# A change to a kernel

A Trainium2 kernel in raw Bass. Each change is traced through the code before it is run; then its result is given, and at the end why.

## The inputs

From the reference program:

~~~python
D_MODEL = 1024
BATCH = 1
SEQ = 256
DEPTH = 2
N_Q_HEADS = 8
N_KV_HEADS = 2
HEAD_DIM = 128
Q_GROUP = N_Q_HEADS // N_KV_HEADS
ATTN_WIDTH = N_Q_HEADS * HEAD_DIM
KV_WIDTH = N_KV_HEADS * HEAD_DIM
ROPE_AXIS_DIM = HEAD_DIM // 2
ROPE_THETA = 10000.0
GRID_W = 64
Q_BLOCK = 128
LRU_WIDTH = D_MODEL
LRU_BLOCKS = 8
LRU_BLOCK_W = LRU_WIDTH // LRU_BLOCKS
CONV_WIDTH = 4
CONV_PAD_LEFT = 2
CONV_PAD_RIGHT = 1
LRU_C = 8.0
N_BRANCHES = 2
IN_WIDTH = ATTN_WIDTH + 2 * KV_WIDTH + 2 * LRU_WIDTH + N_BRANCHES * D_MODEL
D_FF = 2816
N_EXPERTS = 8
TOP_K = 2
EXPERT_FF = 3584
N_DENSE = (DEPTH + 1) // 2
N_MOE = DEPTH // 2
N_MOD = 6
NORM_EPS = 1e-6
MEM_LEN = 256
MLA_HEADS = 6
MLA_NOPE = 64
MLA_ROPE = 32
MLA_V = 64
MLA_Q_RANK = 256
MLA_KV_RANK = 128
DIFF_HEADS = 6
DIFF_HD = 32
MOBA_HEADS = 4
MOBA_HD = 64
MOBA_BLOCK = 256
MOBA_TOPK = 3
MOBA_Q_CHUNK = 32
CROSS_HEADS = 4
CROSS_HD = D_MODEL // CROSS_HEADS
D_FF_2 = 4 * D_MODEL
EPS = 1e-6
NEG = -1e30
C_Q = MLA_Q_RANK
def setup_inputs(seed=0):
    out = dict(first_inputs(seed))
    for name, value in second_inputs(seed + 1).items():
        if name != "x":
            out[name + "_2"] = value
    return out
def setup_inputs(seed=0):
    import zlib
    import numpy as np
    out = dict(_drawn_inputs(seed))
    spreads = {}
    factors = {'q_norm_gain': 7.28,
     'k_norm_gain': 8.0,
     'lru_b_a': 8.0,
     'lru_b_x': 7.102,
     'router_b': 5.774,
     'attn_norm_2': 3.421,
     'mla_q_norm_2': 8.0,
     'mla_kv_norm_2': 8.0,
     'diff_lambda_q1_2': 3.888,
     'diff_lambda_k1_2': 8.0,
     'diff_sub_norm_2': 5.497,
     'cross_norm_2': 8.0,
     'mem_norm_2': 8.0,
     'final_norm_2': 2.878}
    for name, (base, spread) in spreads.items():
        noise = np.random.default_rng([zlib.crc32(name.encode()), seed]).standard_normal(out[name].shape)
        drawn = base * np.exp(spread * noise) if base else spread * noise
        out[name] = __import__('jax').numpy.asarray(drawn.astype(out[name].dtype))
    for name, factor in factors.items():
        out[name] = (out[name] * factor).astype(out[name].dtype)
    return out
~~~

## The kernel

This version passes the check below. Parts that the changes do not touch are left out, as marked.

~~~python
from contextlib import ExitStack
import math
import numpy as np
import concourse.bass as bass
from concourse import mybir
F32 = mybir.dt.float32
F32R = mybir.dt.float32r
I32 = mybir.dt.int32
ACT = mybir.ActivationFunctionType
ALU = mybir.AluOpType
X = mybir.AxisListType.X
P = 128
T = 256
TT = T // P
D = 1024
# ... lines 16 to 24 left out
FF, EXPERTS, EFF = 2816, 8, 3584
# ... lines 26 to 28 left out
EXTRA = TOP_K * T // (P + 1)
TURNS = EXPERTS + EXTRA
# ... lines 31 to 45 left out
RING_A, RING_B, RING_MIX = 5, 7, 4
GROUPS = EFF // 512
# ... lines 48 to 104 left out
    (name, c), half = MIX_ITEMS[n // 2], n % 2
# ... lines 106 to 110 left out
def ffn_steps():
    steps = []
    for j in range(FT + 2):
        if j < FT:
            steps.append(("in", j))
        if j >= 3 and j % 2:
            steps.append(("out", (j - 3) // 2))
    return steps
def expert_slots():
    order = []
    for g in range(GROUPS):
        order += [("gate", g), ("up", g)]
        if g:
            order.append(("down", g - 1))
    return order + [("down", GROUPS - 1)]
def expert_events():
# ... lines 127 to 134 stand in the diff
            events.append(("turn", GROUPS - 1))
        if (what, g, half) == ("down", TURN_AT - 1, 1):
            events.append(("back",))
    return events
def head_and_tail():
    events = expert_events()
    cut = events.index(("piece", 3 * 2 * GROUPS - 5, "up", GROUPS - 1, 1)) + 1
    return events[:cut], events[cut:]
def piece_key(what, g, half):
    return ("moe_" + what if half else "moe_" + what + "_first", g)
# ... lines 145 to 147 left out
def fill_at(s):
    if s < 6:
        return s // 2 + 1, s % 2, 2
    if s in VALUE_STEPS:
        i = VALUE_STEPS.index(s)
# ... lines 153 to 160 left out
class Tiles:
    def __init__(self):
        self.value, self.who, self.nth, self.bank, self.rotation = {}, {}, {}, {}, []
# ... lines 164 to 291 left out
    def experts(self):
# ... lines 293 to 295 left out
        for e in range(TURNS):
# ... lines 297 to 301 left out
        for half in range(2):
            self.add(("no_gather", half), "acc")
        self.expert_part(tail, TURNS - 1)
        for i in range(2 * TT):
            self.add(("last_scatter", i), "dve")
    def expert_part(self, events, e):
        for kind, *at in events:
# ... lines 309 to 317 stand in the diff
                self.add(("back", e), "acc")
    def transposes(self, name, l):
# ... lines 320 to 336 left out
    def add(self, key, who):
        self.value[key] = len(self.value) + 1
        self.who[key] = who
        if who != "acc":
            self.bank[key] = len(self.rotation)
            self.rotation.append(key)
            self.count[who] += 1
            self.nth[key] = self.count[who]
# ... lines 345 to 413 left out
        self.first_half, self.slot, self.ready, self.before = [], [], [], []
# ... lines 415 to 441 left out
        self.at = {key: n for n, key in enumerate(self.items)}
# ... lines 443 to 448 left out
        for half in range(2):
            self.add((name, l, c, half), mix_done_key(l, MIX_AT[name, c] + half))
    def add(self, key, last_read):
        self.items.append(key)
        self.last_read.append(last_read)
# ... lines 454 to 457 left out
    grid_w, theta, half = 64, 10000.0, HD // 4
# ... lines 459 to 465 left out
    half = ROPE // 2
    f = np.float32
    return np.power(f(10000.0), -np.arange(half, dtype=f) / f(half)).astype(f).reshape(1, half)
def program(nc, I, out):
    plan, stream = Tiles(), Stream()
    with ExitStack() as ctx:
        sems = {}
        def sem(name):
            if name not in sems:
                sems[name] = ctx.enter_context(nc.semaphore(name))
            return sems[name]
# ... lines 477 to 480 left out
        assert arena_cols % (4 * HALF_LINE) == HALF_LINE
        ring_mem = ctx.enter_context(nc.sbuf_tensor("ring", [P, RING_A, SLOT], F32))
# ... lines 483 to 489 stand in the diff
            def cut(self, *shape):
                n = int(np.prod(shape))
                v = arena[:, self.pos:self.pos + n]
                self.pos += n
                assert self.pos <= self.end, "the arena is full"
                if len(shape) == 1:
                    return v
                names = "abcd"[:len(shape)]
                return v.rearrange(f"p ({' '.join(names)}) -> p {' '.join(names)}",
                                   **dict(zip(names, shape)))
# ... lines 500 to 566 left out
        mix_hi_early, mix_hi_late = rounded("mix_hi_early", sg_at, 2048), rounded("mix_hi_late", pp_at + HALF_LINE, 2048)
        hT_hi, hT_lo = rounded("hT_hi", sg_at + 2048 + 3 * HALF_LINE, KD, T), rounded("hT_lo", TT * D, KD, T)
        merged_hi, merged_lo = rounded("merged_hi", sg_at + 2048 + 3 * HALF_LINE, KD, T), rounded("merged_lo", TT * D, KD, T)
        attn_hi, attn_lo = rounded("attn_hi", lru_at + SLOT + KD * T, KD, T), rounded("attn_lo", qT_at, KD, T)
        lru_hi = rounded("lru_hi", lru_at + SLOT, KD, T)
        lru_lo = rounded("lru_lo", gx_at, KD, T)
        mod_row = Region(TT * D, KD * T).cut(4, 512)
        tmp1 = Region(xc_at + D, D).cut(2, 512)
        blank = Region(gx_at, D).cut(D)
# ... lines 576 to 579 left out
        hidden_split_moe = rounded("hidden_split_moe", free_at + 2 * HALF_LINE, 2, 512)
        xn_moe = expert.cut(TT, D)
        rows_moe = xn_moe[:, 0]
        to_slots = Region(rope1_at, TT * P).cut(TT, P)
        to_tokens_at = expert.pos
        to_tokens = expert.cut(T)
        slot_index = expert.cut(P)
        y_at = expert.pos
        y_slots = expert.cut(D)
        weighted = Region(y_at, TT * P).cut(TT, P)
        y_hi_at = expert.pos
        expert.cut(512)
        route_at = expert.pos
        silu_moe, hidden_moe = expert.cut(512), expert.cut(512)
        hi_at = expert.pos
        expert.cut(HI_BUFFERS * 2048 + HALF_LINE)
        y_hi, y_lo = rounded("y_hi", y_hi_at, 512), rounded("y_lo", y_at, 2, 512)
        last_y_hi = rounded("last_y_hi", route_at, 2, 512)
        to_tokens_hot = rounded("to_tokens_hot", to_tokens_at, T)
        slot_weight = sums[:, 0, 0:1]
        weights_hi = rounded("weights_hi", hi_at + HALF_LINE, HI_BUFFERS, 2048)
        ring_rest = nc.alloc_sbuf_tensor_at("ring_rest", [P, RING_A, SLOT], F32R,
                                            offset=ring_offset)
        late_rest = rounded("late_rest", late_at, 2, SLOT)
        xg_hi, xg_lo = rounded("xg_hi", TT * D, KD, P), rounded("xg_lo", TT * D + KD * P, KD, P)
        xg = Region(TT * D + KD * P, KD * P).cut(KD, P)
        before_me, all_ones = (Region(y_at + i * P, P).cut(P) for i in range(2))
        gain_row = Region(TT * D, D).cut(D)
        rpp = Region(y_at + 2 * TT * P, 512)
        rw = rpp.cut(KD, EXPERTS)
        rb = rpp.cut(EXPERTS)
        comb = Region(small_at, 22).cut(TT, TURNS)
        place = Region(small_at + 22, 24).cut(TT, TURNS + 1)
# ... lines 613 to 621 left out
        row_sum, row_index = rpp.cut(2 * TT), rsm_at.cut(2 * TT).bitcast(I32)
# ... lines 623 to 710 left out
        ready = [sem(f"slot{h // 2}_{h % 2}_landed") for h in range(2 * RING_B)]
        pe_done = sem("pe_done")
        emptied = {"act": sem("act_emptied"), "dve": sem("dve_emptied")}
        acc_emptied = sem("acc_emptied")
# ... lines 715 to 718 left out
        def bank(key):
            return ps[:, 4 + plan.bank[key] % 4, :]
        def acc(t, c):
            return ps[:, 2 * t + c, :]
        def wait_emptied(eng, key):
            eng.wait_ge(emptied[plan.who[key]], plan.nth[key])
# ... lines 725 to 822 left out
        def step_at(key_of, e, back=0):
            return (value[key_of(1)] - (1 + back) * turn_steps) + e * turn_steps
# ... lines 825 to 830 left out
        def piece_slot(p):
            what, g, half = moe_pieces[p]
            return stream.at["moe", what, 0, g]
        def piece_cols(mem, p):
            what, g, half = moe_pieces[p]
# ... lines 836 to 882 left out
        def _(sp):
            for t in range(TT):
                sp.dma_start(x[:, t], I["x"][0, t * P:(t + 1) * P, :]).then_inc(sem(f"x_landed_{t}"), 16)
            def load(n):
                if stream.items[n][0] == "hold":
                    return
                if stream.before[n]:
                    sp.wait_ge(pe_done, max(value[stream.last_read[b]] for b in stream.before[n]))
                for dst, src in source(stream.items[n]):
                    sp.dma_start(dst, src).then_inc(ready[stream.first_half[n]], 16)
            for n in range(stream.before_experts):
                load(n)
            per_turn = 3 * GROUPS
            slot_per_turn = 16 * per_turn // RING_B
            def load_turn(turn, expert, first):
                for i in range(per_turn):
                    n = stream.before_experts + i
                    s = stream.slot[n]
                    if not first:
                        before = stream.last_read[stream.before[n + per_turn][-1]]
# ... lines 903 to 911 stand in the diff
                        sp.wait_ge(sem("lru_dir_done"), 2 * L)
                        sp.wait_ge(sem("xn_ready"), 3 * 2 * L)
                    what, g = expert_slots()[i]
                    dst, src = expert_source(what, expert, g, slot_mem(s))
                    sp.dma_start(dst, src).then_inc(ready[2 * s], 16)
            def skip_turn(e):
                for n in range(stream.before_experts + per_turn - RING_B, stream.before_experts + per_turn):
# ... lines 919 to 924 stand in the diff
            extra = extra_turns(sp)
            with sp.Fori(EXPERTS, TURNS) as e:
                with sp.If(extra - e > -EXPERTS):
                    load_turn(e, expert_of_turn(sp, e), False)
                with sp.Else():
                    skip_turn(e)
            sp.wait_ge(pe_done, value["moe_up", TURNS - 1, GROUPS - 1])
            sp.dma_start(gain_row, I["final_gain"].rearrange("(o n) -> o n", o=1).partition_broadcast(P))\
                .then_inc(sem("final_gain_landed"), 16)
            for n in range(stream.before_experts + TURNS * per_turn, len(stream.items)):
                load(n)
            for t in range(TT):
                sp.wait_ge(sem("out_ready"), t + 1)
                sp.dma_start(out[0, t * P:(t + 1) * P, :], x[:, t]).then_inc(sem("out_stored"), 16)
            sp.wait_ge(sem("out_stored"), 16 * TT)
        @block.gpsimd
        def _(pool):
# ... lines 942 to 946 left out
            def load(dst, src, name):
                pool.dma_start(dst, src).then_inc(sem(name), 16)
# ... lines 949 to 957 left out
            for i, name in enumerate(("rope_cos", "rope_sin")):
                load(rope1[:, i], I[name].rearrange("(t p) f -> p t f", p=P), "rope1_landed")
            for l in range(L):
                if l:
                    pool.wait_ge(sem("x_part_ready"), 4 * 2)
                load(gains1[:, 0], wide(I["q_norm_gain"][l]), "gains_landed")
                load(gains1[:, 1], wide(I["k_norm_gain"][l]), "gains_landed")
                for i, v in enumerate((2, 5)):
                    load(gb[0:1, i], I["b_mod"][l:l + 1, v * D:(v + 1) * D], "gates_landed")
                if l == 0:
                    pool.wait_ge(pe_done, value["yl", 0, 3])
# ... lines 969 to 974 stand in the diff
            pool.iota(slot_index.bitcast(I32), pattern=[[1, P]], base=0, channel_multiplier=0)\
                .then_inc(sem("route_constants"), 1)
            pool.memset(all_ones, 1.0).then_inc(sem("route_constants"), 1)
# ... lines 978 to 988 stand in the diff
            load(posk_i, I["positions_2"].partition_broadcast(P), "setup2_landed")
            for t in range(TT):
                load(posq_i[:, t:t + 1], I["positions_2"][:, t * P:(t + 1) * P].rearrange("o p -> p o"),
                     "setup2_landed")
            load(inv_freq, I["inv_freq"].partition_broadcast(P), "setup2_landed")
            for l in range(L):
                for i, name in enumerate(("diff_lambda_q1_2", "diff_lambda_k1_2",
                                          "diff_lambda_q2_2", "diff_lambda_k2_2")):
                    load(lams[:, l, i], wide(I[name][l]), "setup2_landed")
# ... lines 998 to 1008 left out
            load(gain_row2, wide(I["final_norm_2"]), "final_norm_landed")
        @block.tensor
        def _(pe):
            freed_seen = {}
            def open_bank(key):
                n = plan.bank[key]
                if n >= 4:
                    before = plan.rotation[n - 4]
                    who, nth = plan.who[before], plan.nth[before]
                    if freed_seen.get(who, 0) < nth:
                        pe.wait_ge(emptied[who], nth)
# ... lines 1020 to 1039 left out
            def turn(name, l, src, sem_name, before):
# ... lines 1041 to 1118 left out
            def mix_out(l, act):
                if acc_uses[0]:
                    pe.wait_ge(acc_emptied, acc_uses[0])
# ... lines 1122 to 1178 left out
            def product_acc_2(l, n, act, order, split):
                pe.wait_ge(acc_emptied, acc_uses[0])
# ... lines 1181 to 1322 left out
            for l in range(L):
                if l:
                    keep_busy(open_bank(("tr1", l, 0)), 8)
                    turn("tr1", l, xn, "xn_ready", 3 * 2 * l)
                    pe.wait_ge(acc_emptied, acc_uses[0])
# ... lines 1328 to 1383 left out
                pe.wait_ge(acc_emptied, acc_uses[0])
                keep_busy(acc(0, 0), 3 if l else 12)
                hT_ready("tr2", l)
                def down(w, act, m, first, last):
# ... lines 1388 to 1392 left out
                if l == 0:
                    for n, (kind, j) in enumerate(steps_ffn):
# ... lines 1395 to 1407 left out
                        else:
                            if j == 0:
                                pe.wait_ge(acc_emptied, acc_uses[0])
# ... lines 1411 to 1450 left out
            def open_at(key_of, e):
                before = plan.rotation[plan.bank[key_of(1)] - 4]
                who = plan.who[before]
                pe.wait_ge(emptied[who], (plan.nth[before] - turn_empties[who]) + e * turn_empties[who])
                return bank(key_of(1))
            def scatter(b, t, c, y_part):
                hot = to_tokens_hot[:, t * P:(t + 1) * P]
                pe.matmul(b, hot, y_part, start=True, stop=False)
                done(pe.matmul(b, hot, y_lo[:, c], start=False, stop=True))
# ... lines 1460 to 1468 left out
            def expert_part(events, e, back=0):
# ... lines 1470 to 1482 left out
                def down(p, g):
                    half = moe_pieces[p][2]
                    pe.wait_ge(sem("moe_rest_ready"), of_turn_at(p + 1, n_pieces, e, back))
                    if g == 0 and half == 0:
                        pe.wait_ge(acc_emptied, base_acc + 1 + e)
                    if g < GROUPS - 1:
                        if half == 0:
                            pe.wait_ge(sem("hidden_moe_ready"), of_turn_at(g + 1, GROUPS + 1, e, back))
                    else:
                        pe.wait_ge(sem("hidden_moe_ready"), of_turn_at(g + 1 + half, GROUPS + 1, e, back))
                    hi = weights_hi[:, p % HI_BUFFERS].rearrange("p (m n) -> p m n", m=2)
                    lo = piece_cols(rest_mem(stream.slot[piece_slot(p)]), p).rearrange("p (m n) -> p m n", m=2)
                    for m in range(2):
                        at = (2 * half + m) * P
                        for q, (w, sx) in enumerate([(hi, 0), (lo, 0), (hi, 1)]):
                            for c in range(2):
                                mm = pe.matmul(acc(0, c), hidden_split_moe[:, sx, at:at + P],
                                               w[:, m, c * 512:(c + 1) * 512],
                                               start=(g == 0 and half == 0 and m == 0 and q == 0),
                                               stop=(g == GROUPS - 1 and half == 1 and m == 1 and q == 2))
                    done(mm)
                for kind, *at in events:
                    if kind == "piece":
                        p, what, g, half = at
                        if what == "down":
                            down(p, g)
                        else:
# ... lines 1510 to 1522 stand in the diff
                        for m in range(4):
                            mm = pe.transpose(acc(1, 1)[:, m * P:(m + 1) * P], hidden_moe[:, m * P:(m + 1) * P], ident)
                        done(mm)
                    else:
                        pe.wait_ge(sem("weighted_ready"), 1 + e)
                        for t in range(TT):
                            mm = pe.transpose(acc(1, 0)[:, t * P:(t + 1) * P], weighted[:, t], ident)
                        done(mm)
            def expert_turn(e):
                pe.wait_ge(sem("slot_rows_landed"), 16 * e)
                for half in range(2):
                    b = open_at(lambda i: ("gather", i, half), e)
                    for i in range(4):
                        k = 4 * half + i
                        mm = pe.transpose(b[:, i * P:(i + 1) * P], rows_moe[:, k * P:(k + 1) * P], ident)
# ... lines 1538 to 1540 left out
            def skipped(e):
                pe.wait_ge(pe_done, (value["moe_up", 0, GROUPS - 1] - turn_steps) + e * turn_steps)
                pe.sem_inc(pe_done, turn_steps)
# ... lines 1544 to 1547 left out
            for j in range(4):
                wait_emptied(pe, plan.rotation[plan.bank["first_gather", 0] + 1 - j])
# ... lines 1550 to 1552 left out
            pe.wait_ge(pe_done, value["moe_up", TURNS - 1, GROUPS - 1])
            pe.sem_inc(pe_done, 2)
            expert_part(moe_tail, TURNS, 1)
            freed_seen["dve"] = plan.nth["moe_up", TURNS - 1, 0]
            freed_seen["act"] = plan.nth["moe_gate", TURNS - 1, 0]
            keep_busy(open_bank(("last_scatter", 0)), 8)
# ... lines 1559 to 1565 stand in the diff
            for l in range(L):
                if l == 0:
                    keep_busy(open_bank(("tr3", l, 0)), 20)
                turn("tr3", l, xn2, "xn2_ready", 3 * 3 * l)
# ... lines 1570 to 1612 left out
                pe.wait_ge(acc_emptied, acc_uses[0])
# ... lines 1614 to 1675 left out
                pe.wait_ge(acc_emptied, acc_uses[0])
# ... lines 1677 to 1718 left out
        def _(act):
# ... lines 1720 to 1725 left out
            def empty(ins, key):
                taken[0] += 1
                assert plan.who[key] == "act" and plan.nth[key] == taken[0], key
                ins.then_inc(emptied["act"], 1)
# ... lines 1730 to 1781 left out
            def copy_memory(l, step):
                key = memory_steps(l)[step]
                act.wait_ge(pe_done, value[key])
                if key[0] == "ck":
                    dst = ckT[:, 2 * key[2]:2 * key[2] + 2].rearrange("p i n -> p (i n)")
                else:
                    dst = cv[:, key[3], 0:512]
                f(dst, ps[:, step % 4, :], ACT.Copy).then_inc(sem("memory_copied"), 1)
# ... lines 1790 to 1832 left out
            def load(dst, src, name):
                act.dma_start(dst, src).then_inc(sem(name), 16)
# ... lines 1835 to 1870 left out
            for l in range(L):
# ... lines 1872 to 1915 left out
                act.wait_ge(emptied["act"], taken[0])
# ... lines 1917 to 1932 left out
                act.wait_ge(emptied["act"], taken[0])
# ... lines 1934 to 1938 left out
                def lru_gates(d):
# ... lines 1940 to 1947 left out
                    act.wait_ge(emptied["act"], taken[0])
# ... lines 1949 to 1970 left out
                    f(merged_hi[:, 2 * j:2 * j + 2], hT[:, 2 * j:2 * j + 2], ACT.Copy)\
                        .then_inc(sem("merged_rounded"), 1)
# ... lines 1973 to 1979 stand in the diff
                lru_gates(0)
                act.wait_ge(sem("xc_ready"), KD * (l + 1))
# ... lines 1982 to 2043 left out
                def round_hidden(j):
                    act.wait_ge(emptied["dve"], plan.nth["ffn", j])
# ... lines 2046 to 2054 left out
                else:
# ... lines 2056 to 2067 left out
                    for n, (kind, j) in enumerate(steps_ffn):
                        if n + 2 < len(steps_ffn):
                            round_weights(n + 2)
                        if kind == "in":
                            b = full(act, ("ffn", j))
                            if j >= 4:
                                act.wait_ge(emptied["dve"], plan.nth["ffn", j - 4])
# ... lines 2075 to 2077 left out
                            if j == FT - 1:
                                round_hidden(j)
# ... lines 2080 to 2087 stand in the diff
                for k in range(4):
                    ins = f(xg[:, k], b[:, k * P:(k + 1) * P], ACT.Identity,
                            scale=scale[:, k:k + 1], bias=shift[:, k:k + 1])
                ins.then_inc(emptied["act"], 1)
# ... lines 2092 to 2102 left out
            def round_last_hidden(e, half):
                if half == 0:
                    act.wait_ge(pe_done, step_at(lambda i: ("moe_T", i, GROUPS - 1), e, 1))
                else:
                    act.wait_ge(pe_done, step_at(lambda i: ("moe_down", i, GROUPS - 2), e, 1))
                    act.wait_ge(sem("hidden_moe_ready"), of_turn_at(GROUPS, GROUPS + 1, e, 1))
                f(hidden_split_moe[:, 0, half * 256:half * 256 + 256], acc(1, 1)[:, half * 256:half * 256 + 256],
                  ACT.Copy).then_inc(sem("hidden_moe_rounded"), 1)
            def expert_head(e):
                for kind, *at in moe_head:
                    if kind == "piece":
                        p, what, g, half = at
                        if (what, half) == ("gate", 1):
                            act.wait_ge(pe_done, step_at(lambda i: ("moe_gate", i, g), e))
                            if g:
                                act.wait_ge(emptied["dve"], nth_at(lambda i: ("moe_up", i, g - 1), e))
# ... lines 2119 to 2128 stand in the diff
                    else:
                        act.wait_ge(pe_done, step_at(lambda i: ("back", i), e))
                        f(to_tokens, acc(1, 0)[:, 0:T], ACT.Copy, accum_out=slot_weight)\
                            .then_inc(sem("to_tokens_ready"), 1)
            def expert_turn(e):
                round_weights_of(0, e)
                evict_tokens(bank(("gather", 1, 0)), step_at(lambda i: ("gather", i, 0), e))
                act.wait_ge(emptied["act"], nth_at(lambda i: ("gather", i, 0), e))
                round_tokens(0)
                round_weights_of(1, e)
                act.wait_ge(emptied["dve"], nth_at(lambda i: ("gather", i, 1), e))
                round_tokens(1)
                round_last_hidden(e, 0)
                round_weights_of(2, e)
# ... lines 2143 to 2149 stand in the diff
                act.wait_ge(emptied["act"], (plan.nth["moe_gate", 0, GROUPS - 1] - n) + e * n)
                act.sem_inc(emptied["act"], n)
                act.wait_ge(sem("hidden_moe_rounded"), e * (GROUPS + 1) - 2)
# ... lines 2153 to 2159 stand in the diff
            evict_tokens(bank(("first_gather", 0)), value["first_gather", 0])
            act.wait_ge(emptied["act"], plan.nth["first_gather", 0])
            round_tokens(0)
            act.wait_ge(emptied["dve"], plan.nth["first_gather", 1])
# ... lines 2164 to 2170 stand in the diff
            for half in range(2):
                round_last_hidden(TURNS, half)
            for n in range(2):
# ... lines 2174 to 2180 stand in the diff
                f(gained_junk[:, 2 * t], x[:, t], ACT.Square, accum_out=st[:, 8 + t:9 + t]).then_inc(sem("x_squared"), 1)
                act.wait_ge(sem("x_gained"), t + 1)
# ... lines 2183 to 2187 left out
            for l in range(L):
# ... lines 2189 to 2199 left out
                act.wait_ge(emptied["act"], taken[0])
# ... lines 2201 to 2318 left out
        def _(dve):
# ... lines 2320 to 2325 left out
            def empty(ins, key):
                taken[0] += 1
                assert plan.who[key] == "dve" and plan.nth[key] == taken[0], (key, taken[0])
                ins.then_inc(emptied["dve"], 1)
            def tt(o, a, b, op):
                return dve.tensor_tensor(o, a, b, op)
# ... lines 2332 to 2340 left out
            def norm_tile(t, src, dst, name):
                inverse_deviation(t)
                for a, z in ((0, D),) if t == 0 else ((0, 512), (512, D)):
                    ts(dst[:, t, a:z], src[:, t, a:z], rstd[:, t:t + 1], ALU.mult).then_inc(sem(name), 1)
# ... lines 2345 to 2358 left out
            def add_branch(order, step, gate, tmp, before_last, after):
                base = parts_added[0]
                parts_added[0] += len(order)
                for i, (t, c) in enumerate(order):
# ... lines 2363 to 2365 left out
                    xs, added = x[:, t, c * 512:(c + 1) * 512], acc(t, c)
# ... lines 2367 to 2371 left out
                    tt(xs, xs, added, ALU.add).then_inc(sem("x_part_ready"), 1)
                after()
                dve.wait_ge(sem("x_part_ready"), base + len(order))
                dve.sem_inc(acc_emptied, 1)
# ... lines 2376 to 2381 left out
            def attention(units, b, l):
                n = len(units)
                probs = probs1 if b == 1 else probs2
                for s in range(n + 3):
                    if s < n:
                        kind, h = units[s]
                        for half in range(2 if kind == "diff" else 1):
# ... lines 2389 to 2391 left out
                            if b == 2:
# ... lines 2393 to 2401 left out
                                dve.wait_ge(emptied["dve"], taken[0])
# ... lines 2403 to 2405 left out
                    if 0 <= s - 1 < n:
                        kind, h = units[s - 1]
                        halves = 2 if kind == "diff" else 1
                        for half in range(halves):
# ... lines 2410 to 2413 left out
                            else:
                                dve.wait_ge(emptied["act"], plan.nth[key])
# ... lines 2416 to 2430 left out
                    if 0 <= s - 2 < n and (b != 2 or s >= n):
# ... lines 2432 to 2435 left out
                        dst = (probsT1 if b == 1 else probsT2)[plan.unit[b, l, u] % 2]
# ... lines 2437 to 2460 left out
                    if b == 2 and s == DIFF_H + 3:
                        dve.wait_ge(emptied["dve"], taken[0])
# ... lines 2463 to 2532 left out
            for l in range(L):
# ... lines 2534 to 2648 left out
                for j in range(5):
                    b = full(dve, ("trq", l, j))
                    dst = qT[:, 2 * j:2 * j + 2] if j < 4 else kT
# ... lines 2652 to 2660 left out
                dve.sem_inc(sem("forward_read"), 1)
# ... lines 2662 to 2664 left out
                dve.sem_inc(sem("lru_dir_done"), 1)
                dve.sem_inc(sem("lru_out_ready"), 1)
# ... lines 2667 to 2680 left out
                for c in range(2):
                    rest_of_piece(29 + 2 * c)
                    for j in range(2 * c, 2 * c + 2):
# ... lines 2684 to 2686 left out
                        dve.wait_ge(emptied["dve"], taken[0])
# ... lines 2688 to 2696 left out
                dve.sem_inc(sem("merged"), 1)
# ... lines 2698 to 2750 left out
            dve.wait_ge(emptied["dve"], taken[0])
# ... lines 2752 to 2781 left out
            dve.wait_ge(emptied["dve"], taken[0])
# ... lines 2783 to 2787 left out
            def tokens_hot(e):
                dve.wait_ge(sem("to_tokens_ready"), 1 + e)
                ts(to_tokens_hot[:, :], to_tokens, 0.0, ALU.is_gt).then_inc(sem("to_tokens_hot_ready"), 1)
# ... lines 2791 to 2796 left out
            def rest_of_routing():
# ... lines 2798 to 2810 left out
                for t in range(TT):
                    dve.tensor_copy(comb[:, t, EXPERTS:TURNS], of_turn_sum[:, TT + t])
                    ins = ts(place[:, t, EXPERTS:TURNS], of_turn_sum[:, t], float(P + 1), ALU.subtract)
# ... lines 2814 to 2826 left out
                ts(row_index, row_sum, 1.0, ALU.mult).then_inc(sem("row_index_ready"), 1)
                dve.wait_ge(sem("row_index_ready"), 1)
            scale, shift = modc[:, 1, 3 * KD:4 * KD], modc[:, 1, 2 * KD:3 * KD]
            def gated_y(before):
                dve.wait_ge(pe_done, before)
# ... lines 2832 to 2839 stand in the diff
                def rest(half):
                    dve.wait_ge(sem("xg_rounded"), (half + 1) + e * 2)
# ... lines 2842 to 2848 left out
                ins.then_inc(emptied["dve"], 1)
# ... lines 2850 to 2855 left out
                   weights_hi[:, p % HI_BUFFERS].bitcast(F32), ALU.subtract).then_inc(sem("moe_rest_ready"), 1)
            def rest_of_hidden(nth, a, z, e, back=0):
# ... lines 2858 to 2865 stand in the diff
                    if kind == "piece":
                        p, what, g, half = at
                        if (what, half) == ("up", 1):
                            dve.wait_ge(pe_done, step_at(lambda i: ("moe_up", i, g), e))
                            dve.wait_ge(emptied["act"], nth_at(lambda i: ("moe_gate", i, g), e))
# ... lines 2871 to 2876 stand in the diff
                                dve.wait_ge(sem("weighted_ready"), 1 + e)
# ... lines 2878 to 2891 stand in the diff
                        tokens_hot(e + 1)
            def expert_turn(e):
                rest_of_weights_of(0, e)
                rest_of_tokens(bank(("gather", 1, 1)), step_at(lambda i: ("gather", i, 1), e), e)
                rest_of_hidden(GROUPS, 0, 256, e, 1)
                rest_of_weights_of(1, e)
                rest_of_hidden(GROUPS + 1, 256, 512, e, 1)
                for p in range(2, 4):
# ... lines 2900 to 2906 stand in the diff
                dve.wait_ge(emptied["dve"], (plan.nth["moe_up", 0, GROUPS - 1] - n) + e * n)
                dve.sem_inc(emptied["dve"], n)
                dve.sem_inc(sem("moe_rest_ready"), n_pieces)
# ... lines 2910 to 2927 stand in the diff
            rest_of_hidden(GROUPS + 1, 256, 512, TURNS, 1)
# ... lines 2929 to 2938 stand in the diff
                    xs = x[:, t, c * 512:(c + 1) * 512]
                    empty(tt(xs, xs, b, ALU.add), ("last_scatter", 2 * t + c))
                dve.wait_ge(emptied["dve"], taken[0])
# ... lines 2942 to 2952 left out
            dve.sem_inc(sem("x_final"), 1)
# ... lines 2954 to 2993 left out
            for l in range(L):
# ... lines 2995 to 3034 left out
                dve.wait_ge(emptied["dve"], taken[0])
# ... lines 3036 to 3048 left out
                dve.sem_inc(sem("mla_assembled"), 1)
# ... lines 3050 to 3068 left out
                dve.sem_inc(emptied["dve"], 2)
# ... lines 3070 to 3144 left out
~~~

## The check

Each version is built for the chip and then run in the instruction-level simulator with its race detector on. The run must end, and the outputs must be finite and agree with the reference within bounds. A version can fail by a data race, a semaphore race, a deadlock, NaN or inf, wrong values, a read of memory that it has not written, or a refusal by the build. The simulator fills memory that was never written with NaN and refuses most reads of bytes that still belong to an earlier tile. The race detector takes semaphore waits and drains, with what follows from them, as order. Queue order serves between TensorE's matmuls and transposes, except in the row-tile case below; on another engine it does not order a compute instruction's write after an earlier compute instruction's read, whatever the distance. It also counts as data races, when nothing orders them, two engines on one PSUM bank and 32-partition quadrant, reads included; two matmuls from different row tiles of one tiling mode into one bank and quadrant; and two Pool instructions in which different Q7 cores both read or both write the same 16 partitions, the cores being counted from each operand's start partition. A wait on an engine's compute instruction covers its earlier compute instructions. Most reads of SBUF or PSUM bytes last written under another tensor's name are refused, padding included.

## Change 1, to the kernel above

~~~diff
--- before.py
+++ after.py
@@ -127,8 +127,6 @@
     events, pieces = [], [(what, g, half) for what, g in expert_slots() for half in range(2)]
     for p, (what, g, half) in enumerate(pieces):
         events.append(("piece", p, what, g, half))
-        if what == "up" and half and g < 2:
-            events.append(("scatter", g))
         if (what, half) == ("gate", 1) and g:
             events.append(("turn", g - 1))
         if (what, g, half) == ("down", GROUPS - 2, 0):
@@ -309,9 +307,6 @@
             if kind == "piece":
                 name, g = piece_key(*at[1:])
                 self.add((name, e, g), {"moe_gate": "act", "moe_up": "dve"}.get(name, "acc"))
-            elif kind == "scatter":
-                for t in range(TT):
-                    self.add(("scatter", e, at[0], t), "dve")
             elif kind == "turn":
                 self.add(("moe_T", e, at[0]), "acc")
             else:
@@ -483,7 +478,9 @@
         def rounded(name, at, *shape):
             return nc.alloc_sbuf_tensor_at(name, [P, *shape], F32R, offset=arena_offset + 4 * at)
         ps = ctx.enter_context(nc.psum_tensor("ps", [P, 8, 512], F32))
-        slot_rows = nc.dram_tensor("slot_rows", (TURNS * P, D), F32).ap()
+        slot_rows, y_rows = (nc.dram_tensor(name, (TURNS * P, D), F32).ap() for name in ("slot_rows", "y_rows"))
+        def rows_of_turn(table, e):
+            return table.rearrange("(e p) d -> e p d", p=P)[bass.ds(e, 1)].rearrange("e p d -> p (e d)")
         class Region:
             def __init__(self, start, size):
                 self.pos, self.end = start, start + size
@@ -903,9 +900,11 @@
                         sp.wait_ge(pe_done, (value[before] - turn_steps) + turn * turn_steps)
                         if i == 0:
                             sp.wait_ge(sem("rows_scattered"), 16 * 2 * TT)
-                            rows_of_turn = slot_rows.rearrange("(e p) d -> e p d", p=P)[bass.ds(turn, 1)]
-                            sp.dma_start(rows_moe, rows_of_turn.rearrange("e p d -> p (e d)"))\
+                            sp.dma_start(rows_moe, rows_of_turn(slot_rows, turn))\
                                 .then_inc(sem("slot_rows_landed"), 16)
+                        if i == RING_B + 2:
+                            sp.wait_ge(sem("y_gated"), 2 * turn)
+                            sp.dma_start(rows_of_turn(y_rows, turn - 1), y_slots).then_inc(sem("y_stored"), 16)
                     elif stream.before[n]:
                         sp.wait_ge(pe_done, max(value[stream.last_read[b]] for b in stream.before[n]))
                     else:
@@ -919,6 +918,8 @@
                     s = stream.slot[n]
                     sp.wait_ge(ready[2 * s], (stream.ready[n] - slot_per_turn) + e * slot_per_turn)
                     sp.sem_inc(ready[2 * s], slot_per_turn)
+                sp.sem_inc(sem("y_stored"), 16)
+            sp.sem_inc(sem("y_stored"), 16)
             load_turn(0, 0, True)
             with sp.Fori(1, EXPERTS) as e:
                 load_turn(e, e, False)
@@ -969,6 +970,7 @@
                     link(pool.memset(blank, 0.0))
                     for e in range(TURNS):
                         load(slot_rows[e * P:(e + 1) * P, :], blank, "slot_rows_blank")
+                        load(y_rows[e * P:(e + 1) * P, :], blank, "slot_rows_blank")
             pool.wait_ge(sem("merged"), L)
             load(rw, I["router_w"][0].rearrange("(k p) e -> p k e", p=P), "router_landed")
             load(rb, wide(I["router_b"][0]), "router_landed")
@@ -978,11 +980,17 @@
             pool.wait_ge(sem("route_constants"), 2)
             pool.affine_select(out=before_me, in_=all_ones, compare_op=ALU.is_gt, fill=0.0, base=0,
                                pattern=[[1, P]], channel_multiplier=-1).then_inc(sem("route_constants"), 1)
-            pool.wait_ge(sem("slot_rows_blank"), 16 * TURNS)
+            pool.wait_ge(sem("slot_rows_blank"), 32 * TURNS)
             pool.wait_ge(sem("row_index_ready"), 1)
             for n in range(2 * TT):
                 pool.indirect_dma_start(slot_rows, bass.IndirectOffsetOnAxis(row_index[:, n:n + 1], 0),
                                         xn_moe[:, n % TT], None).then_inc(sem("rows_scattered"), 16)
+            pool.wait_ge(sem("y_stored"), 16 * TURNS)
+            for n in range(2 * TT):
+                if n >= TT:
+                    pool.wait_ge(sem("y_added"), n - TT + 1)
+                pool.indirect_dma_start(xn_moe[:, n % TT], None, y_rows,
+                                        bass.IndirectOffsetOnAxis(row_index[:, n:n + 1], 0)).then_inc(sem("y_back"), 16)
             pool.wait_ge(pe_done, value["moe_down", TURNS - 1, GROUPS - 1])
             load(mem_nat, I["mem_2"][0].rearrange("(t p) d -> p t d", p=P), "mem_landed")
             pool.wait_ge(emptied["dve"], plan.nth["last_scatter", 2 * TT - 1])
@@ -1510,13 +1518,6 @@
                             if half == 0:
                                 b = open_at(lambda i: ("moe_" + what, i, g), e)
                             project(b, p, g)
-                    elif kind == "scatter":
-                        c = at[0]
-                        if c == 0:
-                            pe.wait_ge(sem("to_tokens_hot_ready"), 1 + e)
-                        pe.wait_ge(sem("y_split_ready"), (c + 1) + e * 2)
-                        for t in range(TT):
-                            scatter(open_at(lambda i: ("scatter", i, c, t), e), t, c, y_hi[:, :])
                     elif kind == "turn":
                         g = at[0]
                         pe.wait_ge(emptied["dve"], nth_at(lambda i: ("moe_up", i, g), e, back))
@@ -1559,7 +1560,7 @@
             pe.wait_ge(sem("to_tokens_hot_ready"), 1 + TURNS)
             for i in range(2 * TT):
                 if i < 2:
-                    pe.wait_ge(sem("y_split_ready"), 2 * TURNS + i + 1)
+                    pe.wait_ge(sem("y_split_ready"), i + 1)
                 scatter(open_bank(("last_scatter", i)), i // 2, i % 2, last_y_hi[:, i % 2])
             pe.wait_ge(acc_emptied, base_acc + 1 + TURNS)
             acc_uses[0] += TURNS + 1
@@ -1973,7 +1974,7 @@
                 g0, sg0, ya0, yl0 = (MIX_AT[name, 0] for name in ("gx", "sg", "ya", "yl"))
                 round_piece(g0 + 3)
                 if l:
-                    act.wait_ge(sem("slot_rows_blank"), 16 * TURNS)
+                    act.wait_ge(sem("slot_rows_blank"), 32 * TURNS)
                 gelu(0)
                 gelu(1)
                 modulation(l, 5)
@@ -2080,8 +2081,8 @@
             act.wait_ge(sem("top_gap"), 1)
             f(gap[:, 4:8], gap[:, 0:4], ACT.Sigmoid).then_inc(sem("top_weights"), 1)
             scale, shift = modc[:, 1, 3 * KD:4 * KD], modc[:, 1, 2 * KD:3 * KD]
-            def round_y(c, dst, e):
-                act.wait_ge(sem("y_gated"), (c + 1) + e * 2)
+            def round_y(c, dst):
+                act.wait_ge(sem("y_gated"), 2 * (TURNS - 1) + c + 1)
                 f(dst, y_slots[:, c * 512:(c + 1) * 512], ACT.Copy).then_inc(sem("y_rounded"), 1)
             def evict_tokens(b, gathered):
                 act.wait_ge(pe_done, gathered)
@@ -2119,10 +2120,6 @@
                             f(silu_moe, bank(("moe_gate", 0, g)), ACT.Silu).then_inc(emptied["act"], 1)
                         if p + HI_BUFFERS < n_pieces:
                             round_weights_of(p + HI_BUFFERS, e)
-                    elif kind == "scatter":
-                        if at[0] == 0:
-                            act.wait_ge(pe_done, step_at(lambda i: ("scatter", i, 0, TT - 1), e))
-                            round_y(1, y_hi[:, :], e)
                     elif kind == "turn":
                         act.wait_ge(pe_done, step_at(lambda i: ("moe_T", i, at[0]), e))
                         f(hidden_split_moe[:, 0, :], acc(1, 1), ACT.Copy).then_inc(sem("hidden_moe_rounded"), 1)
@@ -2143,7 +2140,6 @@
                 round_last_hidden(e, 1)
                 for p in range(3, HI_BUFFERS):
                     round_weights_of(p, e)
-                round_y(0, y_hi[:, :], e)
                 expert_head(e)
             def skipped(e):
                 n = turn_empties["act"]
@@ -2153,7 +2149,6 @@
                 act.sem_inc(sem("hidden_moe_rounded"), GROUPS + 1)
                 act.sem_inc(sem("moe_rounded"), n_pieces)
                 act.sem_inc(sem("to_tokens_ready"), 1)
-                act.sem_inc(sem("y_rounded"), 2)
             taken[0] += 1
             for p in range(2):
                 round_weights_of(p, 0)
@@ -2164,7 +2159,6 @@
             round_tokens(1)
             for p in range(2, 5):
                 round_weights_of(p, 0)
-            round_y(0, y_hi[:, :], 0)
             round_weights_of(5, 0)
             expert_head(0)
             over_turns(act, expert_turn, skipped)
@@ -2174,7 +2168,7 @@
                 round_2(0, n)
             taken[0] += TURNS * turn_empties["act"] - 1
             for c in range(2):
-                round_y(c, last_y_hi[:, c], TURNS)
+                round_y(c, last_y_hi[:, c])
             f(st[:, 2 * TT + 2:2 * TT + 3], eps, ACT.Sqrt)
             for t in range(TT):
                 wait_emptied(act, ("last_scatter", 2 * t + 1))
@@ -2832,8 +2826,8 @@
                 for c in range(2):
                     stt(y_slots[:, c * 512:(c + 1) * 512], acc(0, c), slot_weight,
                         gb[:, 1, c * 512:(c + 1) * 512], ALU.mult, ALU.mult).then_inc(sem("y_gated"), 1)
-            def rest_of_y(c, rounded_part, e):
-                dve.wait_ge(sem("y_rounded"), (c + 1) + e * 2)
+            def rest_of_y(c, rounded_part):
+                dve.wait_ge(sem("y_rounded"), c + 1)
                 tt(y_lo[:, c], y_slots[:, c * 512:(c + 1) * 512], rounded_part.bitcast(F32), ALU.subtract)\
                     .then_inc(sem("y_split_ready"), 1)
             def rest_of_tokens(b, gathered, e):
@@ -2858,8 +2852,8 @@
                 dve.wait_ge(sem("hidden_moe_rounded"), of_turn_at(nth, GROUPS + 1, e, back))
                 tt(hidden_split_moe[:, 1, a:z], acc(1, 1)[:, a:z], hidden_split_moe[:, 0, a:z].bitcast(F32),
                    ALU.subtract).then_inc(sem("hidden_moe_ready"), 1)
-            def first_half_of_y(e):
-                rest_of_y(0, y_hi[:, :], e)
+            def outputs_taken(e):
+                dve.wait_ge(sem("y_gated"), 2 * e)
                 dve.sem_inc(acc_emptied, 1)
             def expert_head(e):
                 for kind, *at in moe_head:
@@ -2871,6 +2865,7 @@
                             tt(hidden_moe, silu_moe, bank(("moe_up", 0, g)), ALU.mult).then_inc(emptied["dve"], 1)
                             if g == TURN_AT - 2:
                                 dve.wait_ge(sem("to_slots_ready"), 1 + e)
+                                dve.wait_ge(sem("y_stored"), 16 + e * 16)
                                 for t in range(TT):
                                     ins = ts(weighted[:, t], to_slots[:, t], comb[:, t, bass.ds(e, 1)], ALU.mult)
                                 ins.then_inc(sem("weighted_ready"), 1)
@@ -2878,14 +2873,6 @@
                                 find_slots(e + 1)
                         if p + HI_BUFFERS - 1 < n_pieces:
                             rest_of_weights_of(p + HI_BUFFERS - 1, e)
-                        if (what, g, half) == ("gate", 1, 0):
-                            rest_of_y(1, y_hi[:, :], e)
-                    elif kind == "scatter":
-                        c = at[0]
-                        for t in range(TT):
-                            dve.wait_ge(pe_done, step_at(lambda n: ("scatter", n, c, t), e))
-                            xs = x[:, t, c * 512:(c + 1) * 512]
-                            tt(xs, xs, bank(("scatter", 0, c, t)), ALU.add).then_inc(emptied["dve"], 1)
                     elif kind == "turn":
                         rest_of_hidden(at[0] + 1, 0, 512, e)
                     else:
@@ -2900,7 +2887,7 @@
                     rest_of_weights_of(p, e)
                 gated_y(step_at(lambda i: ("moe_down", i, GROUPS - 1), e, 1))
                 rest_of_weights_of(4, e)
-                first_half_of_y(e)
+                outputs_taken(e)
                 expert_head(e)
             def skipped(e):
                 n = turn_empties["dve"]
@@ -2910,18 +2897,16 @@
                 dve.sem_inc(sem("hidden_moe_ready"), GROUPS + 1)
                 dve.sem_inc(acc_emptied, 1)
                 dve.sem_inc(sem("to_tokens_hot_ready"), 1)
-                for name in ("y_gated", "y_split_ready"):
-                    dve.sem_inc(sem(name), 2)
+                dve.sem_inc(sem("y_gated"), 2)
             taken[0] += 1
             for p in range(2):
                 rest_of_weights_of(p, 0)
             rest_of_tokens(bank(("first_gather", 1)), value["first_gather", 1], 0)
             for p in range(2, 4):
                 rest_of_weights_of(p, 0)
+            dve.sem_inc(acc_emptied, 1)
             rest_of_routing()
-            gated_y(step_at(lambda i: ("moe_down", i, GROUPS - 1), 0, 1))
             rest_of_weights_of(4, 0)
-            first_half_of_y(0)
             expert_head(0)
             over_turns(dve, expert_turn, skipped)
             rest_of_hidden(GROUPS, 0, 256, TURNS, 1)
@@ -2929,10 +2914,17 @@
             for n in range(2):
                 rest_2(0, n)
             taken[0] += TURNS * turn_empties["dve"] - 1
+            def add_stored(c):
+                for t in range(TT):
+                    dve.wait_ge(sem("y_back"), 16 * (TT * c + t + 1))
+                    tt(x[:, t], x[:, t], xn_moe[:, t], ALU.add).then_inc(sem("y_added"), 1)
+            add_stored(0)
             gated_y(value["moe_down", TURNS - 1, GROUPS - 1])
             for c in range(2):
-                rest_of_y(c, last_y_hi[:, c], TURNS)
+                rest_of_y(c, last_y_hi[:, c])
             dve.sem_inc(acc_emptied, 1)
+            add_stored(1)
+            dve.wait_ge(sem("y_added"), 2 * TT)
             for t in range(TT):
                 for c in range(2):
                     b = full(dve, ("last_scatter", 2 * t + c))
~~~

### Trace

1. The diff, hunk by hunk:
- `expert_events`, `expert_part` in the plan: scatter events go; four fewer rotated banks and pe_done steps per turn.
- DRAM `y_rows` of (TURNS*128, 1024) is added, with helper `rows_of_turn`.
- SP `load_turn`: at i == 9, wait `y_gated` 2*turn, store `y_slots` to rows of turn-1, `y_stored` +16. `skip_turn` adds 16; one more 16 precedes turn 0.
- Pool: a second blank DMA per turn; wait becomes 32*TURNS; at the end four indirect gathers from `y_rows` into `xn_moe`, on `y_back`, with `y_added` waits.
- PE: scatter branch removed; last `y_split_ready` wait is i+1.
- ACT: blank wait 32*TURNS; `round_y` only at the end, into `last_y_hi`; `y_rounded` skip increments removed.
- DVE: `rest_of_y` recounted, `outputs_taken`, `y_stored` wait before `weighted`, turn-0 gating removed, `add_stored` twice at the tail.

2. Constants. EXTRA = 512 // 129 = 3, TURNS = 11, GROUPS = 7, per_turn = 21, RING_B = 7. Rotated banks per turn: gathers 2, gate 7, up 7 = 16, formerly 20. Both are multiples of 4, so `bank(("moe_up", 0, g))` still names the same bank in every turn. The four rotation entries before a gather are gate5, up5, gate6, up6, and `open_at` recomputes from the plan.

3. `y_gated`. Turn 0 no longer gates. Turn 1 gives 2, turn 5 gives 10, turn 10 gives 20, and each skipped turn adds 2. SP waits 2*turn: 2, 10, 20. `outputs_taken(e)` waits 2*e. The final `round_y` waits 2*10 + c + 1 = 21, 22, met by the last `gated_y`. `y_rounded` then reaches 1, 2 and `y_split_ready` 1, 2; PE waits 1 and 2. The counts agree.

4. `y_stored`. Start 16; turn 1 makes 32; turn 10 makes 176 = 16*TURNS. DVE waits 16 + 16*e: 16 at turn 0, 32 at turn 1, 176 at turn 10. Can store e and store e+1 be in flight together? Store e+1 waits for `y_gated` 2*(e+1), issued by DVE after its own wait on store e. No. Could `skip_turn(8)` add 16 while DVE still waits 128 for store 7? SP must pass load 20 of turn 7, which waits for the PE read of item 13 (down 3); whether that follows DVE's wait turns on TURN_AT, whose line is left out. This stays open as a minor risk.

5. Does SP reach i == 9 without needing the DVE step that waits on it? The wait before it is for item 9-7 = 2 (gate 1) of the same turn. The DVE wait stands at up of group TURN_AT-2, late enough for any TURN_AT of 3 or more. `gated_y` precedes it in `expert_turn`. No cycle is seen.

6. Overwrites of `y_slots`. `weighted` shares its first 256 columns. DVE waits `y_stored` before writing it, so the store has read them. The next `gated_y` waits pe_done of the last down, after the PE transposes of `weighted`. Closed by `dve.wait_ge(sem("y_stored"), 16 + e * 16)`.

7. `y_rows` content. Blank DMAs: 2 per turn, 22 DMAs, 352 = 32*11. Pool waits that before scattering, and SP waits `rows_scattered` before turn 1, so each store follows its blank. The last executed turn's rows stay zero, and its outputs come through `last_scatter`; no token is counted twice. A skipped turn does not overwrite that zero.

8. `acc_emptied`. PE waits base_acc + 1 + e at each first down. Turn 0 gets its one from the moved `sem_inc`, turn e from `outputs_taken(e)` after `y_gated` 2*e covers the reads of `acc(0, c)`, and the tail from the last. Those counts close.

9. Removed PE scatters. `to_tokens` is rewritten by ACT after pe_done "back", which PE reaches after `weighted_ready`; DVE's earlier `tokens_hot` read precedes that increment. `slot_weight` is likewise read before. `to_tokens_hot` now has no PE reader until the tail, where `1 + TURNS` is waited.

10. `xn_moe` as gather target. `rows_moe` is its tile 0. Pool waits `y_stored` 176; the last store follows `y_gated`, which follows DVE's wait on the PE gather transposes of that turn. The scatters that read both tiles are covered by SP's `rows_scattered` wait. `row_index` must now survive to the end. Its region line is left out, but it was already read by DMAs concurrent with turn 0, whose buffers are the same in later turns.

11. `y_back`, run by hand. Pool issues n = 0 (to `xn_moe[:, 0]`) and n = 1 (to `xn_moe[:, 1]`) with no wait between: `if n >= TT` is false for both. Both increment `y_back` by 16. DVE waits `16 * (TT * c + t + 1)` = 16 for t = 0. Does 16 mean that gather 0 landed? The Trainium skill's DMA page says that each of 16 engines posts its own +1 and that two DMAs in flight on one semaphore can fill each other's count. Eight from gather 0 and eight from gather 1 meet the wait while half of tile 0 is missing. That wait can be met by different increments.

12. Does anything else order gather 0 before it? Being on the one Pool queue does not: the same page states that DMAs through one queue are not ordered in completion. No other wait sits between. The next waits repeat it: n = 2 is issued after `y_added` 1, with n = 1 not known landed except through the same loose counts; n = 3 waits `y_added` 2, while DVE waits 48 for n = 2, and n = 3 may then be in flight. Only 64 is a full count. Elsewhere the printed code waits either a total (`16 * 2 * TT`, `32 * TURNS`) or separate names (`x_landed_{t}`, one `ready` per slot).

13. The remaining tail. x adds: add_stored(1) on tile t follows its gather, which waited `y_added` of the first pass; `y_added` 4 precedes the last scatter adds. The values would be right if the gathers land in order. `tt` has three SBUF operands and is legal on VectorE; the gather is issued from Pool as required for indirect DMA.

14. Weighing. The shared `y_back` semaphore with partial waits at 16 and 48 is present on every schedule, since gathers 0 and 1 are issued back to back. It would be reported as a semaphore race at the first `add_stored(0)` wait, with the data race on `xn_moe` as its consequence. The skip increment of step 4 is only possible. The likely outcome is a semaphore race; a pass remains possible if completions on the Pool queue are taken as ordered.

Verdict before the run: it fails with a semaphore race (chance of passing: 23 in 100).

### Result

The version failed with a semaphore race.

~~~text
SemaphoreRace: DVE (I-19232) waits for semaphore $141 y_back >= 16, which can be met by Pool (I-996) (incremented it to 16) and also by Pool (I-999) (incremented it to 32): on hardware the wait may pass after either.
~~~

## Trying a fix

Step 11 found it: I-996 and I-999 are likely gathers 0 and 1, and DVE I-19232 is `add_stored(0)` waiting 16 for tile 0. Step 12's 48 repeats the slip. Each `xn_moe` tile needs its own count; gathers can then still overlap.

~~~diff
--- before.py
+++ after.py
@@ -991,5 +991,6 @@
                     pool.wait_ge(sem("y_added"), n - TT + 1)
                 pool.indirect_dma_start(xn_moe[:, n % TT], None, y_rows,
-                                        bass.IndirectOffsetOnAxis(row_index[:, n:n + 1], 0)).then_inc(sem("y_back"), 16)
+                                        bass.IndirectOffsetOnAxis(row_index[:, n:n + 1], 0))\
+                    .then_inc(sem(f"y_back_{n % TT}"), 16)
             pool.wait_ge(pe_done, value["moe_down", TURNS - 1, GROUPS - 1])
             load(mem_nat, I["mem_2"][0].rearrange("(t p) d -> p t d", p=P), "mem_landed")
@@ -2917,5 +2918,5 @@
             def add_stored(c):
                 for t in range(TT):
-                    dve.wait_ge(sem("y_back"), 16 * (TT * c + t + 1))
+                    dve.wait_ge(sem(f"y_back_{t}"), 16 * (c + 1))
                     tt(x[:, t], x[:, t], xn_moe[:, t], ALU.add).then_inc(sem("y_added"), 1)
             add_stored(0)
~~~

Each tile's semaphore gets 16 from gather t, then 16 from gather t + 2. Pool issues the second only after `y_added` t + 1, which follows DVE's wait for 16, so neither wait has two candidates. One more semaphore is used. The remaining risk is a hidden race: `mem_nat` is loaded without waiting for the last `add_stored(1)`, and its region is left out. A pass is likelier than not. Chance of passing: 77 in 100.

The patched version passed the check.

The run passed, so giving each tile its own semaphore cures the fault: gather t + 2 follows the wait for 16 through `y_added`, and both waits take full counts. The two gathers of a pair can still overlap, and nothing of the change is given up. The patched version was not run on a chip. The race that the forecast feared at `mem_nat`, a guess at a left-out region, was not reported.

## Why change 1 failed

An increment that a wait does not count must be ordered after the wait, or after the increments that the wait counts; for the wait at 16, gather 1's increment of `y_back` was ordered after neither. The Trainium skill's DMA page gives the mechanism: up to 16 engines post separate +1 writes, so DMAs that share a semaphore can fill each other's count. The same page describes stale partitions read on trn2 in this pattern, so a chip could add unlanded rows to x. Before the change, DVE added PSUM banks and waited `pe_done` for each.

The trace in hindsight. The forecast was right, by the true cause. Steps 11 and 12 decided it; only the last sentence of step 12 is too broad. The waits on `slot_rows_landed` at `16 * e` and on `y_stored` at `16 + e * 16` take running counts on one name, and they are safe because each later increment is ordered after the wait for the one before. Step 14 names the waits at 16 and 48; the wait at 32 is loose too, since gather 2 may be in flight once `y_added` is 1. Recounted: 512 // 129 = 3, so TURNS = 11; `y_stored` ends at 16 + 160 = 176; the blanks sum to 22 * 16 = 352. Step 4's doubt can be closed from printed lines: ACT and DVE handle "back" only in `expert_head`, so it precedes the cut after up 6, and TURN_AT is at most 5. DVE's wait on `y_stored` then stands at up 3 or earlier, before the `hidden_moe_ready` that PE needs for down 3, which is step 4's item 13. Step 10 left the `row_index` region open; the line that cuts it from `rsm_at` is printed, and the line that places `rsm_at` is not, but the patched version, which still reads it in the last gathers, passed.

To carry over. When a change puts several DMAs on one semaphore, list at each wait the increments that it does not count. Each must be ordered after the wait, or after the increments that the wait counts; where one is ordered after neither, order it, raise the wait to count it too, or give that DMA another semaphore.
